# A change to a kernel

A Trainium2 kernel in raw Bass. Each change is traced through the code before it is run; then its result is given, and at the end why.

## The inputs

From the reference program:

~~~python
D_MODEL = 1024
BATCH = 1
SEQ = 256
DEPTH = 1
DA_HEADS = 8
DA_HEAD_DIM = 64
DA_V_DIM = 2 * DA_HEAD_DIM
DA_QK_W = DA_HEADS * 2 * DA_HEAD_DIM
DA_V_W = DA_HEADS * DA_V_DIM
Q_BLOCK = 128
DIL_PAIRS = ((128, 1), (512, 4), (2048, 16))
DIL_HEADS_PER_GROUP = 4
DIL_HEADS = DIL_HEADS_PER_GROUP * len(DIL_PAIRS)
DIL_HEAD_DIM = 64
DIL_W = DIL_HEADS * DIL_HEAD_DIM
DIL_OUT_W = DIL_HEADS_PER_GROUP * DIL_HEAD_DIM
N_BRANCH = 2
IN_COLS = 2 * DA_QK_W + DA_V_W + 3 * DIL_W + N_BRANCH * D_MODEL
ROPE_THETA = 500000.0
ROT_DIM = 16
D_FF = 2816
EPS = 1e-6
NEG = -1e30
N_META = 16
D_HY = 512
HY_GROUPS = 8
HY_SHORT = 3
HY_EMB = 33
HY_BANDS = (HY_EMB - 1) // 2
HY_FFN = 64
HY_TARGET = 1e-2
HY_DECAY_HI = 0.3
HY_DECAY_LO = 1.5
D_RG = 1024
RG_HEADS = 8
RG_HEAD_DIM = D_RG // RG_HEADS
RG_CONV = 4
RG_C = 8.0
PEER_HEADS = 8
N_KEYS = 128
N_EXPERTS = N_KEYS * N_KEYS
D_KEY = 256
D_HALF = D_KEY // 2
PEER_TOPK = 16
PEER_CHUNK = 16
D_IN = 3 * D_HY + 2 * D_RG + 2 * D_MODEL
def setup_inputs(seed=0):
    out = dict(first_inputs(seed))
    for name, value in second_inputs(seed + 1).items():
        if name != "x":
            out[name + "_2"] = value
    return out
def setup_inputs(seed=0):
    import zlib
    import numpy as np
    out = dict(_drawn_inputs(seed))
    spreads = {}
    factors = {'g_final_2': 8.287,
     'g_mix_2': 2.815,
     'b_gate_2': 7.675,
     'hy_conv_b_2': 2.895,
     'hy_b1_2': 2.889,
     'hy_freq_2': 8.0,
     'rg_gate_b_2': 27.47,
     'g_ffn_2': 30.728,
     'rg_conv_b_2': 6.03}
    for name, (base, spread) in spreads.items():
        noise = np.random.default_rng([zlib.crc32(name.encode()), seed]).standard_normal(out[name].shape)
        drawn = base * np.exp(spread * noise) if base else spread * noise
        out[name] = __import__('jax').numpy.asarray(drawn.astype(out[name].dtype))
    for name, factor in factors.items():
        out[name] = (out[name] * factor).astype(out[name].dtype)
    return out
~~~

## The kernel

This version passes the check below. Parts that the changes do not touch are left out, as marked.

~~~python
import math
from contextlib import ExitStack
import numpy as np
import concourse.bass as bass
from concourse import mybir
F32 = mybir.dt.float32
F32R = mybir.dt.float32r
I32 = mybir.dt.int32
U32 = mybir.dt.uint32
BF16 = mybir.dt.bfloat16
ALU = mybir.AluOpType
ACT = mybir.ActivationFunctionType
AX = mybir.AxisListType
P = 128
D = 1024
KT = D // P
T = 256
NM = 16
L = T + NM
FF = 2816
FT = FF // P
EPS = 1e-6
DA_H = 8
DH = 64
DIL = ((1, 64), (4, 64), (16, 64))
DIL_H = 4
# ... lines 27 to 31 left out
HYT = HY // P
HB = 16
FW = 64
RT = D // P
# ... lines 36 to 43 left out
NS = 6
NW = 3
EARLY = 4
CW = 1024
# ... lines 48 to 54 left out
START, N_CHUNKS = {}, 0
for _name, _n in STAGES:
    START[_name] = N_CHUNKS
    N_CHUNKS += _n
def _split_plan():
    by, hi, lo, before, slot = [], [], [], [], []
# ... lines 61 to 112 left out
def build(nc, x_d, meta_d, pos_d, stream_d, cols_d, w1_d, w2_d, w3_d, zt_d, decay_d, dft_d, idft_d, mask_d, sq_d, keys_d, out_d):
    with ExitStack() as ctx:
# ... lines 115 to 120 left out
        def sem(name):
            return ctx.enter_context(nc.semaphore(name))
# ... lines 123 to 125 left out
        sq = sb("sq", [P, KT, L])
        cols = sb("cols", [P, N_COLS])
        square = sb("square", [P, 3, P])
        ident, swap, ones = square[:, 0, :], square[:, 1, :], square[:, 2, :]
        stat = sb("stat", [P, 2, 32])
        rstd_out = sb("rstd_out", [P, L])
        root_t, rstd_t = stat[:, 0, 0:3], stat[:, 1, 0:3]
        sub_root_t, sub_rstd_t = stat[:, 0, 16:32], stat[:, 1, 16:32]
        small = sb("small", [P, 256])
# ... lines 135 to 140 left out
        ring_lo = over("ring_lo", "ring", 0, [P, NS, CW])
# ... lines 142 to 150 left out
        ps = ctx.enter_context(nc.psum_tensor("ps", [P, 8, 512], F32))
# ... lines 152 to 164 left out
        def col(name, n=0):
            at = COL[name] + n
            return cols[:, at:at + 1]
# ... lines 168 to 202 left out
        raw, rot = s.take(2, T), s.take(2, T)
        qk = s.take(28, T)
        va, vd = s.take(2, D), s.take(2, 3 * DIL_H * DH)
# ... lines 206 to 216 left out
        ffn_act = ffn_part[:, 0, :, :], ffn_part[:, 1, :, :]
# ... lines 218 to 260 left out
        assert s.at <= TOP_AT + 42 * NK
        gates_all = arena[:, :].rearrange("p (e t) -> p e t", t=T)
# ... lines 263 to 268 stand in the diff
        lo_pool, lo_dve = sem("lo_pool"), sem("lo_dve")
        h_hi, h_lo = sem("h_hi"), sem("h_lo")
# ... lines 271 to 273 left out
        loaded_cols, loaded_square, loaded_pos = sem("loaded_cols"), sem("loaded_square"), sem("loaded_pos")
# ... lines 275 to 278 left out
        sq_ready, sq_added = sem("sq_ready"), sem("sq_added")
        ssq_ready, std_ready = sem("ssq_ready"), sem("std_ready")
        rstd_ready, rstd_spread = sem("rstd_ready"), sem("rstd_spread")
# ... lines 282 to 287 stand in the diff
        flt_pe, flt_arg, flt_sin, flt_k = sem("flt_pe"), sem("flt_arg"), sem("flt_sin"), sem("flt_k")
        lam_prod, lam_sum, lam_exp = sem("lam_prod"), sem("lam_sum"), sem("lam_exp")
# ... lines 290 to 292 left out
        qk_ready = sem("qk_ready")
        va_copied, vd_copied, gate_copied = sem("va_copied"), sem("vd_copied"), sem("gate_copied")
# ... lines 295 to 315 left out
        tok_summed, tok_std, tok_rstd = sem("tok_summed"), sem("tok_std"), sem("tok_rstd")
# ... lines 317 to 319 left out
        def acc(n):
            return ps[:, n // 2, (n % 2) * T:(n % 2 + 1) * T]
# ... lines 322 to 327 left out
        def real(buf, k):
            return buf[:, k, NM:L]
        def ffn_up(base, j):
            return base + (1 if j == 0 else 3 * j)
        def ffn_down(base, j):
            return base + (3 * FT - 1 if j == FT - 1 else 3 * j + 4)
        def hi_part(c):
            if c >= START["experts"]:
                return peer_hi[:, SLOT[c], :]
            if SLOT[c] >= 2 * NW:
# ... lines 338 to 348 stand in the diff
            return ps[:, (1, 3)[n] if n < 2 else 4 + n % 2, :]
        def squares_at(n):
            return squared if n in (0, 2, 4) else sq
# ... lines 352 to 366 left out
            return sum(1 for n in range(N_EARLY, e) if joins(n))
        def joins(e):
# ... lines 369 to 374 stand in the diff
            return ps[:, 4 + 2 * t + b, j * P:(j + 1) * P]
        def quad_bank(q):
# ... lines 377 to 379 left out
        def _(sp):
            def part(n):
# ... lines 382 to 384 left out
            part(0)
            part(1)
# ... lines 387 to 391 left out
            sp.dma_start(square[:], sq_d).then_inc(loaded_square, 16)
# ... lines 393 to 409 left out
        def _(pool):
# ... lines 411 to 443 left out
            pool.wait_ge(x_ready, 8 * 4)
# ... lines 445 to 459 left out
        def _(act_e):
# ... lines 461 to 466 left out
            act_e.dma_start(cols[:], cols_d).then_inc(loaded_cols, 16)
# ... lines 468 to 474 stand in the diff
            def sqrt_table():
                A(spare, eps_full, ACT.Sqrt)
            def gained(n, name, half):
                for k in range(KT):
                    if k == 2:
                        root(n, T, half)
                    A(h[:, k, 0:T], acc(k), ACT.Copy, scale=col(name, k)).then_inc(gy_ready, 1)
# ... lines 482 to 496 stand in the diff
                    act_e.wait_ge(chunk_done, later(BEFORE[c] + 1, i, step))
                A(hi_part(c), ring[:, c % NS, :], ACT.Copy).then_inc(hi_ready, 1)
            todo = [0]
            def hi_to(c):
                for n in range(todo[0], c + 1):
                    if BY[n]:
                        hi(n)
                todo[0] = c + 1
            def input_hi(ready, w=T):
                for k in range(KT):
                    act_e.wait_ge(h_ready, ready + k + 1)
                    A(h_parts[0][:, k, L - w:L], h[:, k, L - w:L], ACT.Copy).then_inc(h_hi, 1)
# ... lines 509 to 511 left out
            for k in range(KT):
                if k % 2 == 0:
                    act_e.wait_ge(loaded_part[k // 2], 16)
                A(h_parts[0][:, k, NM:L], real(x, k), ACT.Copy, scale=col("g_pre_ffn1", k)).then_inc(h_hi, 1)
# ... lines 516 to 526 left out
            def ffn(f, base):
# ... lines 528 to 561 left out
                with act_e.Fori(0, (FT - plain) // 2) as i:
                    for m in (plain, plain + 1):
                        turn(m, i, 2)
                todo[0] = base + 3 * FT + 2
            ffn(0, START["ffn1"])
# ... lines 567 to 584 stand in the diff
                hi_to(START["qk"] + n + 5)
                between(n)
            hi_to(START["vd"] + 4)
            act_e.wait_ge(chunk_done, START["vd"])
            act_e.wait_ge(r_kept, 2)
# ... lines 590 to 595 stand in the diff
                    act_e.wait_ge(da_mixed, 2 * (hd - 1))
                for c in range(2):
                    for q in range(2):
                        A(da_p[:, hd % 2, 2 * c + q, :], ps[:, 2 * (hd % 2) + c, q * T:(q + 1) * T], ACT.Exp,
                          bias=small[:, 64 + 8 * (hd % 2) + 2 * c + q:65 + 8 * (hd % 2) + 2 * c + q], scale=DH ** -0.5,
                          accum_out=small[:, 80 + 8 * (hd % 2) + 2 * c + q:81 + 8 * (hd % 2) + 2 * c + q]).then_inc(da_exp, 1)
            da_exps(0)
            for hd in range(DA_H):
                if hd + 1 < DA_H:
                    da_exps(hd + 1)
                hi_to(START["gates"] + hd + 3)
# ... lines 607 to 609 left out
                A(da_at[:, hd % 2, :], ps[:, 6, :], ACT.Copy).then_inc(da_tcopied, 1)
            def dl_exps(j):
                act_e.wait_ge(dl_nbias, j + 1)
                o = 98 + 10 * (j % 2)
                for q in range(2):
                    A(dl_p[j % 2][:, :, q, :], dl_p[j % 2][:, :, q, :], ACT.Exp, bias=small[:, o + 2 + q:o + 3 + q], scale=DH ** -0.5,
                      accum_out=small[:, o + 6 + q:o + 7 + q]).then_inc(dl_exp, 1)
# ... lines 617 to 639 left out
            for hd in range(DA_H):
                act_e.wait_ge(oa_ready, hd + 1)
                A(oa_parts[:, 0, hd, :], oa[:, hd, :], ACT.Copy).then_inc(oa_hi, 1)
# ... lines 643 to 647 left out
            for n in range(KT):
                hi_to(START["proj_a"] + n + 3)
                act_e.wait_ge(merged_ready, n + 1)
                A(merged_parts[:, 0, n, :], mix_bank(n), ACT.Copy).then_inc(merged_hi, 1)
            for b in range(KT // 2):
                hi_to(START["out1"] + 2 * b + 4)
                if b == KT // 2 - 1:
                    hi_to(START["ffn2"] + 3)
                    sqrt_table()
                act_e.wait_ge(chunk_done, START["out1"] + 2 * b + 2)
                squared_in(3, 2 * b, acc(2 * b))
                squared_in(3, 2 * b + 1, acc(2 * b + 1))
            gained(3, "g_post_mix", False)
            for k in range(KT):
                act_e.wait_ge(x_ready, KT + k + 1)
                scaled_hi(4, k, "g_pre_ffn2")
            hi_to(START["ffn2"] + 4)
            root(4, T)
# ... lines 666 to 679 stand in the diff
            for n in range(RT):
                if n < EARLY:
                    act_e.wait_ge(early_scaled, n + 1)
                else:
                    act_e.wait_ge(chunk_done, START["rgx"] + n + 1)
                for d in range(2):
                    A(xc[d][:, n, :], in2_bank(n)[:, 0 if d == 0 else NM:L], ACT.Identity, scale=col("rg_conv_w_2", 4 * d * RT + n), bias=col("rg_conv_b_2", d * RT + n)).then_inc(rg_tap, 1)
                hi_to(START["rgx"] + n + 5)
            for n in range(12):
                part = (2, 1, 0)[n // 4] * HYT + n % 4
                act_e.wait_ge(chunk_done, START["hyena"] + n + 1)
                A(hu[:, n, :], in2_bank(RT + n)[:, 0:L], ACT.Identity, scale=col("hy_conv_w_2", 12 + part), bias=col("hy_conv_b_2", part)).then_inc(hy_tap, 1)
                hi_to(min(START["hyena"] + n + 5, START["rggate"] - 1))
            for d in range(2):
                for g in range(2):
                    for t in range(RT):
# ... lines 696 to 701 left out
                        A(r_g[d][:, t, :] if g == 0 else gate, gate, ACT.Sigmoid, bias=col("rg_gate_b_2", n)).then_inc(rg_sig, 1)
# ... lines 703 to 810 left out
            def expert(done, buf):
                act_e.wait_ge(chunk_done, done)
                A(ge_p[:, buf, :], ps[:, 4 + buf, 0:T], ACT.Gelu_apprx_tanh).then_inc(gelu_ready, 1)
            def tokens_out(t):
                act_e.wait_ge(xt_turned, t + 1)
                for b in range(2):
                    A(x_tok[:, t, b * 512:(b + 1) * 512], ps[:, 6 + b, :], ACT.Copy).then_inc(xt_ready, 1)
# ... lines 818 to 830 left out
            def out_of(t):
                for j in range(4):
                    if j == 0:
                        act_e.wait_ge(tok_turned, 2 * t + 1)
# ... lines 835 to 849 stand in the diff
        @block.vector
        def _(dve):
            steps = [0]
            V = nc.vector
            def link(ins):
                steps[0] += 1
# ... lines 856 to 873 stand in the diff
                for k in range(1, KT):
                    add_square(n, k, w)
                    after(k)
# ... lines 877 to 880 left out
            def norm_in(n, name, src, dst, w):
# ... lines 882 to 884 left out
                for k in range(KT):
                    V.scalar_tensor_tensor(dst(k), src(k), col(name, k), rstd(w), ALU.mult, ALU.mult).then_inc(h_ready, 1)
            def residual(n):
# ... lines 888 to 899 stand in the diff
            def scaled_lo(use, k, name):
                dve.wait_ge(h_hi, use * KT + k + 1)
                V.scalar_tensor_tensor(h_parts[1][:, k, NM:L], real(x, k), col(name, k), h_parts[0][:, k, NM:L].bitcast(F32), ALU.mult, ALU.subtract).then_inc(h_lo, 1)
# ... lines 903 to 910 left out
            def input_lo(use, w=T):
                for k in range(KT):
                    dve.wait_ge(h_hi, use * KT + k + 1)
                    V.tensor_tensor(h_parts[1][:, k, L - w:L], h[:, k, L - w:L], h_parts[0][:, k, L - w:L].bitcast(F32), ALU.subtract).then_inc(h_lo, 1)
            def lo(c, i=0, his=0, los=0):
                dve.wait_ge(hi_ready, later(HI[c], i, his))
                V.tensor_tensor(ring_lo[:, c % NS, :], ring[:, c % NS, :], hi_part(c).bitcast(F32), ALU.subtract).then_inc(lo_dve, 1)
# ... lines 918 to 950 left out
            def ffn(f, base):
                def one(n, done, buf):
# ... lines 953 to 959 left out
                    V.tensor_copy(ffn_act[0][:, buf, :], up).then_inc(act_hi, 1)
                    dve.wait_ge(act_hi, n)
                    V.tensor_tensor(ffn_act[1][:, buf, :], up, ffn_act[0][:, buf, :].bitcast(F32), ALU.subtract).then_inc(act_ready, 1)
# ... lines 963 to 968 left out
                if f == 0:
                    for n in (1, 2):
                        V.tensor_tensor(small[:, n - 1:n], col(f"lambda_q{n}"), col(f"lambda_k{n}"), ALU.mult).then_inc(lam_prod, 1)
                    V.scalar_tensor_tensor(small[:, 32:48], lam, -1.0, lam, ALU.mult, ALU.max).then_inc(lam_e, 1)
# ... lines 973 to 982 left out
                with dve.Fori(0, (FT - plain) // 2) as i:
# ... lines 984 to 991 stand in the diff
            keep_rstd(2)
# ... lines 993 to 995 left out
            def between(n):
# ... lines 997 to 1013 left out
                if n == 25:
                    dve.wait_ge(lam_exp, 2)
# ... lines 1016 to 1029 left out
                    V.tensor_scalar(small[:, 160:176], pl, RG_C, None, ALU.mult).then_inc(sp_ready, 1)
                    V.tensor_scalar(small[:, 176:192], pl, -RG_C, None, ALU.mult).then_inc(sp_ready, 1)
            for n in range(28):
                dve.wait_ge(chunk_done, START["qk"] + n + 1)
                straight = qk_bank(n)[:, 0:T]
                link(V.stream_shuffle(ps[:, 6 + n % 2, 0:T], straight, HALVES))
                link(V.tensor_tensor(straight, straight, rope_c, ALU.mult))
                link(V.tensor_tensor(rot[:, n % 2, :], ps[:, 6 + n % 2, 0:T], rope_s, ALU.mult))
# ... lines 1038 to 1047 stand in the diff
            def da_max(hd):
                dve.wait_ge(da_scores, hd + 1)
                o = 8 * (hd % 2)
                link(V.tensor_reduce(small[:, 48 + o:52 + o], ps[:, 2 * (hd % 2):2 * (hd % 2) + 2, :].rearrange("p c (q k) -> p c q k", q=2), AX.X, ALU.max, negate=True))
                V.tensor_scalar(small[:, 64 + o:68 + o], small[:, 48 + o:52 + o], DH ** -0.5, None, ALU.mult).then_inc(da_nbias, 1)
            def da_mix(hd):
                dve.wait_ge(da_exp, 4 * (hd + 1))
                o = 80 + 8 * (hd % 2)
                link(V.reciprocal(small[:, o:o + 4], small[:, o:o + 4]))
                link(V.tensor_scalar(small[:, o + 2:o + 4], small[:, o + 2:o + 4], small[:, 7:8], None, ALU.mult))
                if hd >= 2:
                    dve.wait_ge(da_turned, hd - 1)
                for q in range(2):
                    link(V.tensor_scalar(da_t[:, q, :], da_p[:, hd % 2, 2 + q, :], small[:, o + 2 + q:o + 3 + q], None, ALU.mult))
                    V.scalar_tensor_tensor(da_a[:, hd % 2, q, :], da_p[:, hd % 2, q, :], small[:, o + q:o + q + 1], da_t[:, q, :], ALU.mult, ALU.add).then_inc(da_mixed, 1)
# ... lines 1063 to 1127 left out
            for n in range(KT):
                link(V.tensor_tensor(merged[:, n, :], acc(n), sg[:, 8 + n, :], ALU.mult))
# ... lines 1130 to 1136 left out
            add_squares(3)
            residual(3)
            add_squares(4, lambda k: scaled_lo(2, k - 3, "g_pre_ffn2") if k >= 3 else None)
            for k in range(KT - 3, KT):
                scaled_lo(2, k, "g_pre_ffn2")
# ... lines 1142 to 1149 stand in the diff
                    inverse(6, L)
                early_low(0, k, early_rgx, x[:, k, :], NORMS[6])
            norm_in(6, NORMS[6], lambda k: x[:, k, :], lambda k: h[:, k, :], L)
            def scale_early(n):
                dve.wait_ge(chunk_done, START["rgx"] + n + 1)
# ... lines 1155 to 1158 left out
            for n in range(RT):
# ... lines 1160 to 1162 left out
                src = in2_bank(n)
                for j in range(1, 4):
                    if j > 1:
                        dve.wait_ge(dve_step, steps[0] - 1)
                    V.scalar_tensor_tensor(xc[0][:, n, j:L], src[:, 0:L - j], col("rg_conv_w_2", j * RT + n), xc[0][:, n, j:L], ALU.mult, ALU.add).then_inc(dve_step, 1)
# ... lines 1168 to 1176 left out
            for n in range(12):
                dve.wait_ge(hy_tap, n + 1)
                src = in2_bank(RT + n)
                part = (2, 1, 0)[n // 4] * HYT + n % 4
# ... lines 1181 to 1434 left out
            def expert(tile, n, buf, part):
                dve.wait_ge(gelu_ready, n)
                V.tensor_tensor(act_p[:, buf, :], ge_p[:, buf, :], tile, ALU.mult).then_inc(act_gated, 1)
                dve.wait_ge(act_gated, n + (2 * FT - NA))
                V.tensor_copy(peer_part[0][:, part, :], act_p[:, buf, :]).then_inc(act_hi, 1)
                dve.wait_ge(act_hi, n + 2 * FT)
                V.tensor_tensor(peer_part[1][:, part, :], act_p[:, buf, :], peer_part[0][:, part, :].bitcast(F32), ALU.subtract).then_inc(peer_act, 1)
# ... lines 1442 to 1452 left out
            def add_tokens(t):
                if t == 0:
                    dve.wait_ge(xt_ready, 4)
                    dve.wait_ge(y_done, 7)
                else:
                    dve.wait_ge(chunk_done, N_CHUNKS)
                for b in range(2):
# ... lines 1460 to 1468 stand in the diff
            def out_of(t):
                dve.wait_ge(tok_turned, 2 * t + 2)
                for j in range(4):
                    V.tensor_scalar(h[:, 4 + j, NM + t * P:NM + (t + 1) * P], turned_back(t, 1, j), col(NORMS[8], 4 + j), None, ALU.mult).then_inc(out_dve, 1)
# ... lines 1473 to 1479 left out
        def _(pe):
            M = nc.tensor.matmul
            def land(c):
                pe.wait_ge(landed[c % NS], 16 * (c // NS + 1))
# ... lines 1484 to 1490 left out
            def product(out, c, cols_at, parts, start, stop):
                w_hi, w_lo = hi_part(c)[:, cols_at:cols_at + P], ring_lo[:, c % NS, cols_at:cols_at + P]
                M(out, w_hi, parts[0], start=start, stop=False, skip_group_check=True)
                M(out, w_hi, parts[1], start=False, stop=False, skip_group_check=True)
                return M(out, w_lo, parts[0], start=False, stop=stop, skip_group_check=True)
            def tile(c, out, parts, ready=None, beside=None):
                low(c)
                for k in range(KT):
                    if ready:
                        pe.wait_ge(ready[0], ready[1] + k + 1)
                    ins = product(out, c, k * P, parts(k), k == 0, k == KT - 1)
# ... lines 1502 to 1506 left out
            def h_real(k):
# ... lines 1508 to 1510 left out
            def spread(out, column, tn):
# ... lines 1512 to 1524 stand in the diff
            def warm_up(n):
                for _ in range(n):
                    M(ps[:, 6, T:T + P], ident, ident, start=True, stop=True)
            def opening(first, outs, begins, parts, hi_sem, lo_sem, seen, n=None, late=(0, 0, 0, 0), w=T, sum_at=None, spread_at=None):
                for step in range(KT + max(late)):
                    if step < KT:
                        pe.wait_ge(hi_sem, seen + step + 1)
                    for m, out in enumerate(outs):
                        c, k = first + m, step - late[m]
                        if not 0 <= k < KT:
                            continue
                        if k == 0:
                            low(c)
                        M(out, hi_part(c)[:, k * P:(k + 1) * P], parts(k)[0], start=(k == 0 and begins[m]), stop=False, skip_group_check=True)
                        M(out, ring_lo[:, c % NS, k * P:(k + 1) * P], parts(k)[0], start=False, stop=False, skip_group_check=True)
                    if step == sum_at:
                        sum_of(n, w)
                    if step == spread_at:
                        spread_rstd(n, w)
                if n is not None and sum_at is None:
                    sum_of(n, w)
                for pair in range(0, len(outs), 2):
                    for k in range(KT):
                        pe.wait_ge(lo_sem, seen + k + 1)
                        for m in (pair, pair + 1):
                            ins = M(outs[m], hi_part(first + m)[:, k * P:(k + 1) * P], parts(k)[1], start=False, stop=(k == KT - 1), skip_group_check=True)
                            if k == KT - 1:
                                ins.then_inc(chunk_done, 1)
                    if n is not None and pair == 0 and spread_at is None:
                        spread_rstd(n, w)
# ... lines 1555 to 1557 left out
            def ffn(f, base):
                def half(j, buf, part, i=0, step=0, beside=None):
                    c = ffn_up(base, j) - 1 + part
                    low(c, i, step)
                    for k in range(KT):
                        if j == 0 and part == 0:
                            pe.wait_ge(h_lo, k + 1)
# ... lines 1565 to 1568 left out
                def norm_beside(k):
                    if k == 1:
                        pe.wait_ge(loaded_square, 16)
                        sum_of(0)
                    if k == 6:
                        spread_rstd(0)
                def first(j, buf, i=0, step=0):
                    half(j, buf, 0, i, step)
                    half(j, buf, 1, i, step)
# ... lines 1578 to 1590 stand in the diff
                    pe.wait_ge(act_ready, i * 2 + (f * FT + m) if step else f * FT + m)
                    second(m - 1, (m - 1) % 2, False, False, i, step)
# ... lines 1593 to 1597 left out
                else:
                    opening(base, [ps[:, 4 + m // 2, m % 2 * T:(m % 2 + 1) * T] for m in range(4)], (True, False, True, False), h_real, h_hi, h_lo, 2 * KT, 4)
                pe.wait_ge(act_ready, f * FT + 1)
                second(0, 0, True, False)
                plain = 2
                if f == 0:
# ... lines 1604 to 1607 left out
                    M(ps[0:FW, 7, 0:L], w1[0:2 * HB + 1, :], zt[0:2 * HB + 1, :], start=True, stop=True).then_inc(flt_pe, 1)
# ... lines 1609 to 1611 left out
                    M(ps[0:FW, 7, 0:L], w2[0:FW, :], hdn[0:FW, :], start=True, stop=True).then_inc(flt_pe, 1)
# ... lines 1613 to 1615 left out
                with pe.Fori(0, (FT - plain) // 2) as i:
                    for m in (plain, plain + 1):
# ... lines 1618 to 1626 stand in the diff
                    pe.wait_ge(qk_ready, 6)
                if n in (8, 11, 14):
# ... lines 1629 to 1634 left out
                    for d in range(2):
                        ins = M(ps[0:tn, 1 + d, :], hdn[0:FW + 1, t0:t0 + tn], w3[0:FW + 1, d * HY:(d + 1) * HY], start=True, stop=True)
                    ins.then_inc(flt_pe, 1)
                if n in (17, 20, 23):
                    m = (n - 17) // 3
                    f0, fn = LT[m]
                    pe.wait_ge(flt_k, 6 + 2 * m)
                    for d, src in ((0, ksum), (1, kdif)):
# ... lines 1643 to 1657 stand in the diff
                    turned = m + 1
            pe.wait_ge(flt_k, 12)
            pe.wait_ge(qk_ready, 26)
            for name, width, b0 in (("va", D, 0), ("vd", 3 * DIL_H * DH, 4)):
                if b0:
                    pe.wait_ge(qk_ready, 28)
# ... lines 1664 to 1685 left out
                ins = tile(START["gates"] + n, gate_bank(n), h_real, None, beside)
# ... lines 1687 to 1789 left out
            opening(START["out1"], [acc(0), acc(1)], (True, False), merged_of, merged_hi, merged_lo, 0)
            for n in range(2, KT):
                tile(START["out1"] + n, acc(n), merged_of).then_inc(chunk_done, 1)
            sum_of(3)
# ... lines 1794 to 1801 stand in the diff
                if n >= 6:
                    pe.wait_ge(rg_conv, n - 5)
                tile(START["rgx"] + n, in2_bank(n)[:, 0:L], h_all, (h_lo, 3 * KT) if n == EARLY else None).then_inc(chunk_done, 1)
# ... lines 1805 to 1810 left out
            for d in range(2):
                w = L if d == 0 else T
                for g in range(2):
                    c = START["rggate"] + 2 * d + g
                    land(c)
                    for t in range(RT):
# ... lines 1817 to 1823 left out
                        M(side_bank(n)[:, 0:w], ring[:, c % NS, t * P:(t + 1) * P], xc[d][:, t, :], start=True, stop=True).then_inc(rg_gated if t < RT - 1 else chunk_done, 1)
# ... lines 1825 to 1913 left out
            def second(e, begin=False, end=False, i=0, step=0, los=0):
# ... lines 1915 to 1917 left out
                for t in range(2):
                    a_hi, a_lo = (part[:, e % 3, t * P:(t + 1) * P] for part in peer_part)
                    for b in range(2):
                        w_hi, w_lo = (part[:, b * 512:(b + 1) * 512] for part in (hi_part(c), ring_lo[:, c % NS, :]))
# ... lines 1922 to 1991 left out
def _stream(i):
# ... lines 1993 to 2002 left out
    qa, ka, va, qd, kd, vd, ga, gb = (w[:, a:b] for a, b in zip(cuts[:-1], cuts[1:]))
# ... lines 2004 to 2046 left out
def _constants():
# ... lines 2048 to 2070 left out
    sq = np.stack([np.eye(P, dtype=f32), swap, np.ones((P, P), f32)], 1)
# ... lines 2072 to 2096 left out
~~~

## The check

Each version is built for the chip and then run in the instruction-level simulator with its race detector on. The run must end, and the outputs must be finite and agree with the reference within bounds. A version can fail by a data race, a semaphore race, a deadlock, NaN or inf, wrong values, a read of memory that it has not written, or a refusal by the build. The simulator fills memory that was never written with NaN and refuses most reads of bytes that still belong to an earlier tile. The race detector takes semaphore waits and drains, with what follows from them, as order. Queue order serves between TensorE's matmuls and transposes, except in the row-tile case below; on another engine it does not order a compute instruction's write after an earlier compute instruction's read, whatever the distance. It also counts as data races, when nothing orders them, two engines on one PSUM bank and 32-partition quadrant, reads included; two matmuls from different row tiles of one tiling mode into one bank and quadrant; and two Pool instructions in which different Q7 cores both read or both write the same 16 partitions, the cores being counted from each operand's start partition. A wait on an engine's compute instruction covers its earlier compute instructions. Most reads of SBUF or PSUM bytes last written under another tensor's name are refused, padding included.

## Change 1, to the kernel above

~~~diff
--- before.py
+++ after.py
@@ -263,6 +263,10 @@
         x_tok = arena[:, 0:2 * D].rearrange("p (a d) -> p a d", a=2)
         sq_tok = sq.rearrange("p k l -> p (k l)")[:, 0:D]
         sum_t, part_t = small[:, 244:247], small[:, 247:248]
+        sums_of = small[:, 192:198].rearrange("p (a b) -> p a b", a=2)
+        y_tok = h.rearrange("p k l -> p (k l)")[:, 0:2 * D].rearrange("p (a d) -> p a d", a=2)
+        squares_tok = sq.rearrange("p k l -> p (k l)")[:, 0:4 * 512].rearrange("p (a d) -> p a d", a=4)
+        root_of = raw[:, :, 0:P]
         landed = [sem(f"landed{i}") for i in range(NS)]
         chunk_done = sem("chunk_done")
         hi_ready = sem("hi_ready")
@@ -282,6 +286,8 @@
         sub_rstd, sub_spread = sem("sub_rstd"), sem("sub_spread")
         early_hi, early_lo, early_scaled = sem("early_hi"), sem("early_lo"), sem("early_scaled")
         h_ready, x_ready = sem("h_ready"), sem("x_ready")
+        y_kept, y_kept_last, diag_ready, y_turned = sem("y_kept"), sem("y_kept_last"), sem("diag_ready"), sem("y_turned")
+        half_summed, part_ready = sem("half_summed"), sem("part_ready")
         y_done, gy_ready, r_kept, scaled, eps_set = sem("y_done"), sem("gy_ready"), sem("r_kept"), sem("scaled"), sem("eps_set")
         warm_set = sem("warm_set")
         loaded_part = [sem(f"loaded_part{n}") for n in range(KT // 2)]
@@ -338,11 +344,11 @@
                 return low_hi[:, SLOT[c] - 2 * NW, :]
             return main_hi[:, SLOT[c], :] if SLOT[c] < NW else more_hi[:, SLOT[c] - NW, :]
         def qk_bank(n):
-            return ps[:, (4, 5, 0, 1, 2, 3)[n] if n < 6 else (4, 5, 0, 3)[(n - 6) % 4], :]
+            return ps[:, (4, 5, 2, 3, 0, 1)[n] if n < 6 else (4, 5, 3, 0)[(n - 6) % 4], :]
         def mix_bank(n):
             return ps[:, 4 + n % 4, 0:T]
         def in2_bank(n):
-            return ps[:, (4, 5, 0, 1, 2, 3)[n % 6], :]
+            return ps[:, (4, 5, 2, 3, 0, 1)[n % 6], :]
         def side_bank(n):
             return ps[:, (6, 7, 4, 5)[n % 4], :]
         def wq_bank(n):
@@ -369,6 +375,10 @@
             return min(q for q in range(QUADS + 1) if up_to(q) > e)
         def late_bank(e):
             return ps[:, 2 + e % 2 if e < NA - AFTER else 4 + e % 2, :]
+        def sums_before(n):
+            return (0, 2, 3, 4, 6, 7).index(n)
+        def turned_x(k):
+            return ps[:, (6, 7, 0, 1)[k % 4], (k // 4) * T:(k // 4 + 1) * T]
         def by_token(t, b):
             return ps[:, 2 * t + b, :]
         def turned_back(t, b, j):
@@ -468,7 +478,7 @@
             def squared_in(n, k, src, w=T):
                 A(squares_at(n)[:, k, 0:w] if k else running(n, w), src, ACT.Square).then_inc(sq_ready, 1)
             def root(n, w, half=False):
-                act_e.wait_ge(ssq_ready, n + 1)
+                act_e.wait_ge(ssq_ready, sums_before(n) + 1)
                 for p, c in token_tiles(w):
                     ins = A(root_t[0:p, c], ps[0:p, 6, c], ACT.Sqrt, scale=(4.0 if half else 1.0) / D, bias=(eps_half if half else eps_full)[0:p, :])
                 ins.then_inc(std_ready, 1)
@@ -482,15 +492,19 @@
             def scaled_hi(n, k, name):
                 A(h_parts[0][:, k, NM:L], real(x, k), ACT.Copy, scale=col(name, k)).then_inc(h_hi, 1)
                 squared_in(n, k, real(x, k))
-            def down_squares(n, f, base):
-                for b in range(KT // 2):
-                    if b < KT // 2 - 1:
-                        act_e.wait_ge(y_done, 3 * f + b + 1)
-                    else:
-                        hi_to(base + 3 * FT + 3)
-                        act_e.wait_ge(chunk_done, base + 3 * FT)
-                    squared_in(n, 2 * b, acc(2 * b))
-                    squared_in(n, 2 * b + 1, acc(2 * b + 1))
+            def token_roots(f, base):
+                def summed(n, src, into):
+                    A(squares_tok[:, n, :], src, ACT.Square, accum_out=into).then_inc(tok_summed, 1)
+                    if n:
+                        act_e.wait_ge(tok_summed, 3 * f + n + 1)
+                        act_e.wait_ge(part_ready, 2 * f + n)
+                        A(root_t[:, n - 1:n], into, ACT.Sqrt, scale=4.0 / D, bias=sums_of[:, n - 1, 2:3]).then_inc(tok_std, 1)
+                for b in range(2):
+                    act_e.wait_ge(y_kept, 3 * f + b + 1)
+                    summed(b, y_tok[:, 0, b * 512:(b + 1) * 512], sums_of[:, 0, b:b + 1])
+                act_e.wait_ge(chunk_done, base + 3 * FT)
+                summed(2, by_token(1, 1), sums_of[:, 1, 1:2])
+                A(y_tok[:, 1, 512:1024], by_token(1, 1), ACT.Copy).then_inc(y_kept_last, 1)
             def hi(c, i=0, step=0):
                 act_e.wait_ge(landed[c % NS], later(16 * (c // NS + 1), i, step // NS * 16))
                 if BEFORE[c] is not None:
@@ -567,18 +581,18 @@
             act_e.dma_start(mask, mask_d).then_inc(loaded_mask, 16)
             sqrt_table()
             hi_to(START["qk"] + 2)
-            down_squares(1, 0, START["ffn1"])
-            gained(1, "g_post_ffn1", True)
-            hi_to(START["qk"] + 4)
+            token_roots(0, START["ffn1"])
+            hi_to(START["qk"] + 3)
             for k in range(KT):
                 act_e.wait_ge(x_ready, k + 1)
                 scaled_hi(2, k, "g_pre_mix")
+            hi_to(START["qk"] + 4)
             root(2, T)
             hi_to(START["qk"] + 5)
             def between(n):
                 if n == 0:
                     act_e.wait_ge(lam_sum, 1)
-                    A(small[:, 4:6], ps[:, 3, 0:2], ACT.Exp).then_inc(lam_exp, 1)
+                    A(small[:, 4:6], ps[:, 1, 0:2], ACT.Exp).then_inc(lam_exp, 1)
                     act_e.wait_ge(lam_e, 1)
                     A(small[:, 16:32], small[:, 32:48], ACT.Exp, scale=-1.0).then_inc(lam_exp, 1)
             for n in range(28):
@@ -590,6 +604,10 @@
             for b in range(4):
                 A(va[:, b // 2, (b % 2) * 512:(b % 2 + 1) * 512], ps[:, b, :], ACT.Copy, scale=rstd_t[:, b // 2:b // 2 + 1]).then_inc(va_copied, 1)
             hi_to(START["gates"] + 2)
+            act_e.wait_ge(chunk_done, START["gates"])
+            for b in range(4):
+                c0, cn = (b % 2) * 512, (512, 256)[b % 2]
+                A(vd[:, b // 2, c0:c0 + cn], ps[:, 4 + b, 0:cn], ACT.Copy, scale=rstd_t[:, b // 2:b // 2 + 1]).then_inc(vd_copied, 1)
             def da_exps(hd):
                 act_e.wait_ge(da_nbias, hd + 1)
                 if hd >= 2:
@@ -666,14 +684,14 @@
             ffn(1, START["ffn2"])
             sqrt_table()
             hi_to(START["rgx"] + 2)
-            down_squares(5, 1, START["ffn2"])
-            gained(5, "g_post_ffn2", True)
-            hi_to(START["rgx"] + 4)
+            token_roots(1, START["ffn2"])
+            hi_to(START["rgx"] + 3)
             act_e.wait_ge(loaded_small, 16 * N_SMALL)
             for k in range(KT):
                 act_e.wait_ge(x_ready, 2 * KT + k + 1)
                 A(early_rgx[0][:, k, :], x[:, k, :], ACT.Copy, scale=col(NORMS[6], k)).then_inc(early_hi, 1)
                 squared_in(6, k, x[:, k, :], L)
+            hi_to(START["rgx"] + 4)
             root(6, L)
             hi_to(START["rgx"] + 5)
             input_hi(0, L)
@@ -835,15 +853,15 @@
                     A(h[:, j, NM + t * P:NM + (t + 1) * P], turned_back(t, 0, j), ACT.Copy, scale=col(NORMS[8], j)).then_inc(out_act, 1)
             act_e.wait_ge(xt_added, 2)
             A(sq_tok, x_tok[:, 0, :], ACT.Square, accum_out=sum_t[:, 0:1]).then_inc(tok_summed, 1)
-            act_e.wait_ge(tok_summed, 1)
+            act_e.wait_ge(tok_summed, 7)
             A(root_t[:, 0:1], sum_t[:, 0:1], ACT.Sqrt, scale=1.0 / D, bias=eps_full).then_inc(tok_std, 1)
             act_e.wait_ge(xt_added, 3)
             A(sq_tok[:, 0:512], x_tok[:, 1, 0:512], ACT.Square, accum_out=sum_t[:, 1:2]).then_inc(tok_summed, 1)
-            act_e.wait_ge(tok_summed, 2)
+            act_e.wait_ge(tok_summed, 8)
             A(part_t, sum_t[:, 1:2], ACT.Identity, scale=1.0 / D, bias=eps_full).then_inc(tok_summed, 1)
             act_e.wait_ge(xt_added, 4)
             A(sq_tok[:, 512:1024], x_tok[:, 1, 512:1024], ACT.Square, accum_out=sum_t[:, 2:3]).then_inc(tok_summed, 1)
-            act_e.wait_ge(tok_summed, 4)
+            act_e.wait_ge(tok_summed, 10)
             A(root_t[:, 1:2], sum_t[:, 2:3], ACT.Sqrt, scale=1.0 / D, bias=part_t).then_inc(tok_std, 1)
             out_of(0)
             out_of(1)
@@ -856,18 +874,18 @@
                 ins.then_inc(dve_step, 1)
                 dve.wait_ge(dve_step, steps[0])
             def inverse(n, w):
-                dve.wait_ge(std_ready, n + 1)
+                dve.wait_ge(std_ready, sums_before(n) + 1)
                 for p, c in token_tiles(w):
                     ins = V.reciprocal(rstd_t[0:p, c], root_t[0:p, c])
                 ins.then_inc(rstd_ready, 1)
             def inverse_root(n, w):
                 if n != 6:
                     inverse(n, w)
-                dve.wait_ge(rstd_spread, n + 1)
+                dve.wait_ge(rstd_spread, sums_before(n) + 1)
             def add_square(n, k, w=T):
-                dve.wait_ge(sq_ready, KT * n + k + 1)
+                dve.wait_ge(sq_ready, KT * sums_before(n) + k + 1)
                 if k > 1:
-                    dve.wait_ge(sq_added, (KT - 1) * n + k - 1)
+                    dve.wait_ge(sq_added, (KT - 1) * sums_before(n) + k - 1)
                 total = running(n, w)
                 V.tensor_tensor(total if k < KT - 1 else squares_at(n)[:, 0, 0:w], total, squares_at(n)[:, k, 0:w], ALU.add).then_inc(sq_added, 1)
             def add_squares(n, after=lambda k: None, w=T):
@@ -888,12 +906,32 @@
                 inverse_root(n, T)
                 for k in range(KT + 1):
                     if k < KT:
-                        dve.wait_ge(gy_ready, n // 2 * KT + (k | 1) + 1)
+                        dve.wait_ge(gy_ready, (k | 1) + 1)
                         V.tensor_tensor(acc(k), h[:, k, 0:T], rstd(T), ALU.mult).then_inc(dve_step, 1)
                         steps[0] += 1
                     if k:
                         dve.wait_ge(dve_step, steps[0] - (k < KT))
                         V.tensor_tensor(real(x, k - 1), real(x, k - 1), acc(k - 1), ALU.add).then_inc(x_ready, 1)
+            def root_diagonal(f, t):
+                dve.wait_ge(tok_std, 2 * f + t + 1)
+                V.reciprocal(rstd_t[:, t:t + 1], root_t[:, t:t + 1]).then_inc(tok_rstd, 1)
+                dve.wait_ge(tok_rstd, 2 * f + t + 1)
+                V.tensor_scalar(root_of[:, t, :], ident, rstd_t[:, t:t + 1], None, ALU.mult).then_inc(diag_ready, 1)
+            def residual_by_token(f, base, name):
+                for n, (t, b) in enumerate(((0, 0), (0, 1), (1, 0))):
+                    dve.wait_ge(y_done, 3 * f + n + 1)
+                    V.tensor_copy(y_tok[:, t, b * 512:(b + 1) * 512], by_token(t, b)).then_inc(y_kept, 1)
+                dve.wait_ge(tok_summed, 3 * f + 1)
+                V.tensor_scalar(sums_of[:, 0, 2:3], sums_of[:, 0, 0:1], 4.0 / D, 4.0 * EPS, ALU.mult, ALU.add).then_inc(part_ready, 1)
+                dve.wait_ge(y_kept, 3 * f + 3)
+                V.scalar_tensor_tensor(squares_tok[:, 3, :], by_token(1, 0), 1.0, y_tok[:, 1, 0:512], ALU.mult, ALU.mult, accum_out=sums_of[:, 1, 0:1]).then_inc(half_summed, 1)
+                dve.wait_ge(half_summed, f + 1)
+                V.tensor_scalar(sums_of[:, 1, 2:3], sums_of[:, 1, 0:1], 4.0 / D, 4.0 * EPS, ALU.mult, ALU.add).then_inc(part_ready, 1)
+                root_diagonal(f, 0)
+                root_diagonal(f, 1)
+                for k in range(KT):
+                    dve.wait_ge(y_turned, KT * f + k + 1)
+                    V.scalar_tensor_tensor(real(x, k), turned_x(k), col(name, k), real(x, k), ALU.mult, ALU.add).then_inc(x_ready, 1)
             def early_low(seen, k, parts, src, name):
                 dve.wait_ge(early_hi, seen + k + 1)
                 V.scalar_tensor_tensor(parts[1][:, k, :], src, col(name, k), parts[0][:, k, :].bitcast(F32), ALU.mult, ALU.subtract).then_inc(early_lo, 1)
@@ -984,8 +1022,8 @@
                     for m in (plain, plain + 1):
                         turn_of(m, i, 2)
             ffn(0, START["ffn1"])
-            add_squares(1)
-            residual(1)
+            dve.wait_ge(loaded_square, 16)
+            residual_by_token(0, START["ffn1"], "g_post_ffn1")
             add_squares(2, lambda k: scaled_lo(1, k - 3, "g_pre_mix") if k >= 3 else None)
             for k in range(KT - 3, KT):
                 scaled_lo(1, k, "g_pre_mix")
@@ -1038,10 +1076,6 @@
                 V.tensor_tensor(qk[:, n, :], rot[:, n % 2, :], straight, ALU.add).then_inc(qk_ready, 1)
                 dve.wait_ge(qk_ready, n + 1)
                 between(n)
-            dve.wait_ge(chunk_done, START["gates"])
-            for b in range(4):
-                c0, cn = (b % 2) * 512, (512, 256)[b % 2]
-                V.tensor_scalar(vd[:, b // 2, c0:c0 + cn], ps[:, 4 + b, 0:cn], rstd_t[:, b // 2:b // 2 + 1], None, ALU.mult).then_inc(vd_copied, 1)
             def gate_scale(n):
                 dve.wait_ge(chunk_done, START["gates"] + n + 1)
                 V.tensor_tensor(sg[:, n, :], gate_bank(n), rstd_out[:, 0:T], ALU.mult).then_inc(gate_copied, 1)
@@ -1142,8 +1176,7 @@
             lo(START["ffn2"] + 4)
             keep_rstd(4)
             ffn(1, START["ffn2"])
-            add_squares(5)
-            residual(5)
+            residual_by_token(1, START["ffn2"], "g_post_ffn2")
             add_squares(6, w=L)
             for k in range(KT):
                 if k == KT // 2:
@@ -1460,9 +1493,9 @@
                     piece = x_tok[:, t, b * 512:(b + 1) * 512]
                     V.tensor_tensor(piece, piece, by_token(t, b), ALU.add).then_inc(xt_added, 1)
             def scale_tokens(t):
-                dve.wait_ge(tok_std, t + 1)
+                dve.wait_ge(tok_std, 4 + t + 1)
                 V.reciprocal(rstd_t[:, t:t + 1], root_t[:, t:t + 1]).then_inc(tok_rstd, 1)
-                dve.wait_ge(tok_rstd, t + 1)
+                dve.wait_ge(tok_rstd, 4 + t + 1)
                 for b in range(2):
                     piece = x_tok[:, t, b * 512:(b + 1) * 512]
                     V.tensor_scalar(piece, piece, rstd_t[:, t:t + 1], None, ALU.mult).then_inc(tok_scaled, 1)
@@ -1512,13 +1545,13 @@
                 return M(out, column.to_broadcast([tn, P]), ident[0:tn, 0:tn], start=True, stop=True)
             def sum_of(n, w=T):
                 if n:
-                    pe.wait_ge(std_ready, n)
-                pe.wait_ge(sq_added, (KT - 1) * (n + 1))
+                    pe.wait_ge(std_ready, sums_before(n))
+                pe.wait_ge(sq_added, (KT - 1) * (sums_before(n) + 1))
                 for t, (t0, tn) in enumerate(LT[0:2] if w == T else LT):
                     ins = M(ps[0:tn, 6, t:t + 1], squares_at(n)[:, 0, t0:t0 + tn], ones[:, 0:1], start=(t == 0), stop=True, skip_group_check=True)
                 ins.then_inc(ssq_ready, 1)
             def spread_rstd(n, w=T):
-                pe.wait_ge(rstd_ready, n + 1)
+                pe.wait_ge(rstd_ready, sums_before(n) + 1)
                 for t, (t0, tn) in enumerate(LT[0:2] if w == T else LT):
                     ins = spread(ps[:, 7, t0:t0 + tn], rstd_t[0:tn, t:t + 1], tn)
                 ins.then_inc(rstd_spread, 1)
@@ -1578,13 +1611,16 @@
                 def second(j, buf, begin, end, i=0, step=0):
                     c = ffn_down(base, j)
                     low(c, i, step)
-                    for t in range(KT):
-                        ins = product(acc(t), c, t * P, (ffn_act[0][:, buf, :], ffn_act[1][:, buf, :]), begin and t % 2 == 0, end)
-                        if end and t % 2 and t < KT - 1:
-                            ins.then_inc(y_done, 1)
+                    for t in range(2):
+                        a_hi, a_lo = (part[:, buf, t * P:(t + 1) * P] for part in ffn_act)
+                        for b in range(2):
+                            w_hi, w_lo = (part[:, b * 512:(b + 1) * 512] for part in (hi_part(c), ring_lo[:, c % NS, :]))
+                            M(by_token(t, b), a_hi, w_hi, start=begin, stop=False)
+                            M(by_token(t, b), a_hi, w_lo, start=False, stop=False)
+                            ins = M(by_token(t, b), a_lo, w_hi, start=False, stop=end)
+                            if end and t + b < 2:
+                                ins.then_inc(y_done, 1)
                     ins.then_inc(chunk_done, 1)
-                    if end:
-                        sum_of(4 * f + 1)
                 def turn(m, i=0, step=0):
                     pe.wait_ge(act_ready, i * 2 + (f * FT + m - 1) if step else f * FT + m - 1)
                     first(m, m % 2, i, 2 * step)
@@ -1618,9 +1654,20 @@
                         turn(m, i, 2)
                 pe.wait_ge(act_ready, f * FT + FT)
                 second(FT - 1, (FT - 1) % 2, False, True)
+            def turn_back(f):
+                for t in range(2):
+                    pe.wait_ge(y_kept, 3 * f + 2 + t)
+                    pe.wait_ge(diag_ready, 2 * f + t + 1)
+                    for k in range(KT):
+                        if t and k == KT // 2:
+                            pe.wait_ge(y_kept_last, f + 1)
+                        if t and k >= KT // 2:
+                            pe.wait_ge(x_ready, 2 * KT * f + k - 3)
+                        ins = M(turned_x(k)[:, t * P:(t + 1) * P], y_tok[:, t, k * P:(k + 1) * P], root_of[:, t, :], start=True, stop=True)
+                        if t:
+                            ins.then_inc(y_turned, 1)
             ffn(0, START["ffn1"])
-            spread_rstd(1)
-            warm_up(6)
+            turn_back(0)
             def between(n):
                 if n == 8:
                     pe.wait_ge(iota_ready, 1)
@@ -1643,15 +1690,15 @@
                         for k, (t0, tn) in enumerate(LT):
                             ins = M(ps[0:fn, 1 + d, :], dft[0:tn, k, d, f0:f0 + fn], src[0:tn, k, :], start=(k == 0), stop=(k == 2))
                     ins.then_inc(flt_pe, 1)
-            opening(START["qk"], [qk_bank(m)[:, 0:T] for m in range(4)], (True,) * 4, h_real, h_hi, h_lo, KT, 2, (0, 0, 2, 4))
+            opening(START["qk"], [qk_bank(m)[:, 0:T] for m in range(4)], (True,) * 4, h_real, h_hi, h_lo, KT, 2, (0, 0, 0, 2))
             pe.wait_ge(lam_prod, 2)
-            M(ps[:, 3, 0:2], ones, small[:, 0:2], start=True, stop=True).then_inc(lam_sum, 1)
+            M(ps[:, 1, 0:2], ones, small[:, 0:2], start=True, stop=True).then_inc(lam_sum, 1)
             turned = 0
             for n in range(4, 28):
                 if n == 5:
                     pe.wait_ge(lam_exp, 1)
                 elif n > 5:
-                    pe.wait_ge(qk_ready, n - 5 if n < 9 else n - 3)
+                    pe.wait_ge(qk_ready, n - 5 if n < 8 else n - 4 if n == 8 else n - 3)
                 tile(START["qk"] + n, qk_bank(n)[:, 0:T], h_real).then_inc(chunk_done, 1)
                 for m in range(turned, min(turned + 2, n)):
                     between(m + 1)
@@ -1794,8 +1841,7 @@
             spread_rstd(3)
             warm_up(6)
             ffn(1, START["ffn2"])
-            spread_rstd(5)
-            warm_up(6)
+            turn_back(1)
             opening(START["rgx"], [in2_bank(m)[:, 0:L] for m in range(4)], (True,) * 4, lambda k: (early_rgx[0][:, k, :], early_rgx[1][:, k, :]),
                     early_hi, early_lo, 0, 6, (0, 0, KT, KT), L, KT + 1, KT + 6)
             for n in range(4, RT):
~~~

### Trace

**Step 1. Hunks in order.**
- New views: `sums_of` = `small[:,192:198]`, `y_tok` = flat `h[0:2048]`, `squares_tok` = flat `sq[0:2048]`, `root_of` in `raw`.
- Six semaphores added.
- `qk_bank` becomes 4,5,2,3,0,1 then 4,5,3,0; `in2_bank` becomes 4,5,2,3,0,1.
- `sums_before` renumbers norms 0,2,3,4,6,7; `turned_x` uses banks 6,7,0,1.
- ScalarE: `root` renumbered, `down_squares` replaced by `token_roots`, `hi_to` calls moved, lambda read from bank 1, `vd` copies received.
- Final norm: `tok_summed` 7, 8, 10.
- VectorE: renumbered waits, `gy_ready` base, `root_diagonal`, `residual_by_token`, `vd` copies removed, `tok_std`/`tok_rstd` offset 4.
- TensorE: `sum_of`/`spread_rstd` renumbered, `second` by token, `turn_back`, warm-ups removed, qk lateness (0,0,0,2), lambda to bank 1, wait n-4 at n=8.

**Step 2. Shapes and arithmetic of `second`.** `M(by_token(t, b), a_hi, w_hi, start=begin...)` gives 128 tokens by 512 columns, exactly one bank 2t+b. The three terms are hi·hi, hi·lo, lo·hi. The start flag falls on the first matmul of each bank only, and each bank holds one group, so no other start clears its bits. With `end`, `t + b < 2` holds for (0,0), (0,1), (1,0): three `y_done`. Bank 3 ends with `chunk_done`. VectorE waits 3f+1..3f+3, ScalarE waits `base + 3 * FT`. The counts meet.

**Step 3. Root.** The removed path used scale 4/D and the half eps. Now slot 2 of `sums_of` gets s0·4/D + 4·EPS, and Sqrt adds 4/D·s1: the same 2·sqrt(mean + eps) if `eps_half` is four EPS. Token tile 0 takes both halves from `y_tok`. Tile 1 takes the first from VectorE's `scalar_tensor_tensor`, which has only one PSUM input, and the second from bank 3. ScalarE waits `tok_summed` 3f+n+1 before reading its own accumulator: 2 and 3 at f=0, 5 and 6 at f=1. `part_ready` gives 2f+1 and 2f+2. Nothing is read without its producer's wait.

**Step 4. Do the shared token semaphores still agree at the end?** `tok_summed` stands at 6 before the final norm; its four increments give 7, 8, 9, 10, and the waits are 7, 8, 10. `tok_std` and `tok_rstd` stand at 4 and the waits are 5 and 6. They agree.

**Step 5. Norm numbering.** At n=2, `sum_of` waits `std_ready` 1 and `sq_added` 14; `root` waits `ssq_ready` 2; `inverse` waits `std_ready` 2; spread waits `rstd_ready` 2. At n=6 the values are 4, 35, 5, 5, 5. Squares: `sq_ready` starts from 8·4 = 32 at n=6. `gained` now runs only for n=3, so `gy_ready` base 0 fits. The uses for n=7 are left out, but the helpers printed derive from the same function.

**Step 6. `turn_back` as PSUM traffic.** At t=0 TensorE waits `y_kept` 3f+2 and `diag_ready` 2f+1, then writes banks 6,7,0,1. Are banks 0,1 still being read? The two VectorE copies are done at `y_kept` 3f+2, and ScalarE squares the SBUF copy. Banks 6 and 7: earlier VectorE reads precede `y_kept`, earlier ScalarE reads precede `tok_std`, hence `diag_ready`. ScalarE may still read bank 3 and VectorE bank 2, which are not written here.
At t=1, k=0 finishes bank 6 and raises `y_turned`. VectorE may read bank 6 while TensorE goes on to 7, 0, 1. k=4 returns to bank 6 behind `x_ready` 16f+1; k=7 returns to bank 1 behind 16f+4. Before f=1 `x_ready` is 8+8=16, so the base is right. The columns above 512 are guarded by `y_kept_last` at k=4. Each matmul is a complete group; both token halves are written before VectorE's read.

**Step 7. Cyclic wait?** ScalarE's bank 3 part needs `part_ready` 2f+2, which needs only `tok_summed` 3f+1, `y_kept` and `half_summed`. `root_diagonal` needs `tok_std`. TensorE needs `diag_ready`, and `x_ready` needs `y_turned` of lower k. No edge returns.

**Step 8. Reuse of `h`, `sq`, `stat`.** VectorE's f=1 copies into `h` follow its own residual reads, closed by `dve.wait_ge(dve_step, steps[0] - (k < KT))`. `norm_in(6)` rewrites `h` after `y_turned` 16, so TensorE's reads are done. VectorE's junk write into slot 3 of `squares_tok` precedes `part_ready`, which ScalarE has awaited before the next norm's squares. `rstd_t`, read for the diagonal, is rewritten by `inverse(2)`: same-engine order would not serve, but `diag_ready` → TensorE → `y_turned` → VectorE does. Whether `raw` or `small[192:198]` is shared with something live stands in left-out lines.

**Step 9. Opening of qk after `turn_back`.** It writes banks 4,5,2,3. VectorE's last bank 2 read precedes `diag_ready`; ScalarE's Copy from bank 3 is `y_kept_last`. VectorE may still read banks 6,7,0,1, untouched until `sum_of(2)`, which waits `sq_added` 14, after the residual. Removing `warm_up(6)` removes bank 6 writes that would now meet those reads. The lateness makes `low(qk+2)` due at step 0; `hi_to(START["qk"] + 3)` comes before the scaled parts. The moved `hi(qk+4)` now follows them, and formerly preceded them, so it cannot need their result.

**Step 10. qk bank reuse.** Lambda writes bank 1 after all `h_lo` waits; n=4 takes bank 0; n=5 takes bank 1 behind `lam_exp` 1. n=6: bank 4, needs `qk_ready` 1, has 1. n=7: 2. n=8: bank 3, previous n=3, needs 4, has 4. n=9: bank 0, previous n=4, needs 5, has 6. n=12: bank 3, previous n=8, needs 9, has 9. n=27: bank 5, previous n=23, needs 24, has 24. The filter uses banks 1 and 2, last used by n=5 and n=2, behind `qk_ready` 6. `va` in banks 0–3 waits 26; n=24 and 25 used banks 3 and 0.

**Step 11. rgx.** The opening uses 4,5,2,3; n=4 and 5 take banks 0,1 after the `early_lo` waits, which follow all `turned_x` reads. From n=6 `rg_conv` n-5 matches period six. Bank 6 for `sum_of(6)` is behind `sq_added` 35.

**Step 12. `vd` on ScalarE.** The copies wait `chunk_done` gates and increment `vd_copied` four times, as before. `rstd_t` is safe: ScalarE waited `r_kept` 2, and the next write follows a later ScalarE root. `da_exps` already depended on VectorE passing that same chunk, so no new cycle forms. TensorE's waits on `vd_copied` are left out.

**Step 13. Weighing.** No printed line yields a fault. The riskiest access is `turned_x` returning to banks 6,7,0,1 while VectorE drains them, closed by `pe.wait_ge(x_ready, 2 * KT * f + k - 3)`. What remains is aliasing of `raw` and `small[192:198]` in unseen lines. The forecast is a pass, with a data race as the main alternative.

Verdict before the run: it passes the check (chance of passing: 77 in 100).

### Result

The version passed the check. It also gave the right result on a Trainium2 chip.

## Why change 1 passed

A near version failed with a data race:

~~~text
PsumBankConflict: PSUM bank conflict (core 0): DVE READ(ps) and the earlier PE WRITE(ps) both use PSUM bank 6, partitions 0-31, and nothing orders them: the earlier instruction is PE instruction #1349 and engine DVE is only synchronized with PE instructions through #1348.
Prior Instruction I-7351 :  PE Matmult out=[dt.float32@ps_set+3456:[[4096, 128], [1, 128]]] in=[dt.float32@arena_set+2560:[[32768, 128], [1, 128]], dt.float32@h_set+1152:[[2176, 128], [1, 128]]] start_tensor_calc=True stop_tensor_calc=True tile_size=(128, 128) tile_position=(0, 0)  update:S[y_turned]++1
[cut]
~~~

From that version to this one:

~~~diff
--- before.py
+++ after.py
@@ -379,5 +379,5 @@
             return (0, 2, 3, 4, 6, 7).index(n)
         def turned_x(k):
-            return ps[:, (6, 7, 0, 1)[k // 2], (k % 2) * T:(k % 2 + 1) * T]
+            return ps[:, (6, 7, 0, 1)[k % 4], (k // 4) * T:(k // 4 + 1) * T]
         def by_token(t, b):
             return ps[:, 2 * t + b, :]
@@ -1662,4 +1662,6 @@
                         if t and k == KT // 2:
                             pe.wait_ge(y_kept_last, f + 1)
+                        if t and k >= KT // 2:
+                            pe.wait_ge(x_ready, 2 * KT * f + k - 3)
                         ins = M(turned_x(k)[:, t * P:(t + 1) * P], y_tok[:, t, k * P:(k + 1) * P], root_of[:, t, :], start=True, stop=True)
                         if t:
~~~

The easiest place to break is `turned_x`: TensorE writes products into banks 6, 7, 0, 1 while VectorE adds them into x. In `residual_by_token`, VectorE waits only `y_turned` KT * f + k + 1, so it may read product k while TensorE issues k+1.

The near version mapped `(6, 7, 0, 1)[k // 2]`, putting k=0 and k=1 in bank 6. Its message names a matmul with output at ps+3456, which is bank 6, column 384, and input at h+1152. That is t=1, k=1. VectorE was synchronized only through #1348, and its read of k=1 would first wait for the `y_turned` increment that #1349 makes, so its bank 6 read is that of k=0. The columns differ, yet the bank and quadrant are the same. The PSUM page says that any such pair of engines collides on the chip when both access the bank and quadrant at once; the near version on a chip: not run.

Here `k % 4` gives four successive products four banks. The first return is k=4 to bank 6, behind `pe.wait_ge(x_ready, 2 * KT * f + k - 3)`: 16f+1, the add of k=0. k=7 returns to bank 1 behind 16f+4, the add of k=3. `x_ready` stands at 0 before f=0 and at 16 before f=1, after `residual_by_token` and `residual(3)`. Both lines are needed: the mapping separates neighbours, the wait covers the return.

The trace in hindsight. Step 6 decided it: it saw VectorE reading bank 6 while TensorE goes on to 7, 0, 1, and closed the return with 16f+1 and 16f+4, both right on recount. One clause of step 6 is false, without effect on the verdict: once TensorE has waited `diag_ready` 2f+1, VectorE can no longer be reading bank 2, because its last read there raises `half_summed`, which VectorE awaits before `root_diagonal`; step 9 states this rightly. Steps 3, 8 and 12 left `eps_half`, the sharing of `raw` and `small[192:198]`, and TensorE's waits on `vd_copied` to unseen lines; the passing check settles the last two for this version in the simulator, and the chip run gave the right values. Step 5 took the n=7 uses from the helpers alone, and that held.

To carry over. When one engine drains PSUM products while TensorE is still writing later ones, map each product to its bank, check that neighbouring products share a bank and quadrant only where the reader waits for the last of them or TensorE waits for the reader between them, and check that each return to a bank waits, directly or through another engine, until the reader is done with the previous product there, unless the reader starts on that previous product only behind a wait that covers the returning write.
